# A change to a kernel

A Trainium2 kernel in raw Bass. Each change is traced through the code before it is run; then its result is given, and at the end why.

## The inputs

From the reference program:

~~~python
D_MODEL = 1024
BATCH = 1
SEQ = 512
DEPTH = 1
HEAD_DIM = 64
Q_BLOCK = 128
A_HEADS = 4
A_PATTERNS = ((128, 1), (512, 4), (2048, 16))
A_GROUPS = 3
A_WIDTH = A_HEADS * HEAD_DIM
B_HEADS = 4
B_WIDTH = B_HEADS * HEAD_DIM
IDX_HEADS = 4
IDX_DIM = 64
TOPK_MAX = 256
C_HEADS = 4
C_WIDTH = C_HEADS * HEAD_DIM
C_LORA_W = 32
C_LORA_A = 32
C_LORA_G = 64
C_LORA_V = 16
C_IN = 3 * C_WIDTH + C_LORA_W + C_LORA_A + C_LORA_G
C_GN_EPS = 64e-5
D_HEADS = 4
D_INNER = D_HEADS * HEAD_DIM
D_GROUPS = 2
D_STATE = 64
D_CONV = 4
D_CHUNK = 128
D_XBC = D_INNER + 2 * D_GROUPS * D_STATE
D_NORM_EPS = 1e-5
N_BRANCH = 4
BRANCH_WIDTH = 256
N_EXPERT_GROUPS = 4
EXPERTS_PER_GROUP = 8
N_EXPERTS = N_EXPERT_GROUPS * EXPERTS_PER_GROUP
TOP_K_EXPERTS = 2
D_EXPERT = 512
MOE_BLOCK = 128
LN_EPS = 1e-5
DEEPNORM_ALPHA = (2 * DEPTH) ** 0.25
DEEPNORM_BETA = (8 * DEPTH) ** -0.25
IN_WIDTH = sum(size for _, size in IN_SEGMENTS)
_first_inputs = first_inputs
_narrow_inputs = first_inputs
def setup_inputs(seed=0):
    out = dict(first_inputs(seed))
    for name, value in second_inputs(seed + 1).items():
        if name != "x":
            out[name + "_2"] = value
    return out
def setup_inputs(seed=0):
    import zlib
    import numpy as np
    out = dict(_drawn_inputs(seed))
    spreads = {}
    factors = {'ctx_2': 8.0,
     'c_ctx_2': 5.579,
     'b_ada_2': 8.0,
     'g_attn_2': 8.0,
     'w_in_2': 3.884,
     'g_qa_2': 8.0,
     'w_uq_2': 8.0,
     'g_kva_2': 8.0,
     'w_ukv_2': 6.491,
     'g_mla_q_2': 8.0,
     'g_mla_k_2': 8.0,
     'g_na_q_2': 8.0,
     'g_na_k_2': 8.0,
     'rpb_2': 8.0,
     'w_mla_o_2': 6.539,
     'w_na_o_2': 4.628,
     'w_out_2': 3.965,
     'g_mlp_2': 6.758}
    for name, (base, spread) in spreads.items():
        noise = np.random.default_rng([zlib.crc32(name.encode()), seed]).standard_normal(out[name].shape)
        drawn = base * np.exp(spread * noise) if base else spread * noise
        out[name] = jnp.asarray(drawn.astype(out[name].dtype))
    for name, factor in factors.items():
        out[name] = (out[name] * factor).astype(out[name].dtype)
    return out
~~~

## The kernel

This version passes the check below. Parts that the changes do not touch are left out, as marked.

~~~python
from contextlib import ExitStack
import concourse.bass as bass
from concourse import mybir
F32 = mybir.dt.float32
I32 = mybir.dt.int32
U32 = mybir.dt.uint32
ALU = mybir.AluOpType
ACT = mybir.ActivationFunctionType
AX = mybir.AxisListType.X
P = 128
BANK = 512
BANKS = 8
T = 512
TT = T // P
# ... lines 15 to 23 left out
A_W = A_H * HD
OFF_A = 0
OFF_B = OFF_A + 3 * A_G * A_W
# ... lines 27 to 42 left out
        self.nc, self.A, self.out, self.groups = nc, A, out, 0
# ... lines 44 to 49 left out
class Group:
    def __init__(self, pe, evac, on, tile=None, after=(), needs=(), other=None, pool="", reads=(), dma=False):
        self.dma, self.awaited = dma, None
        self.pe, self.evac, self.on, self.tile, self.other = pe, evac, on, tile, other
        self.after, self.needs, self.pool, self.reads = tuple(after), tuple(needs), pool, tuple(reads)
class Entry:
    def __init__(self, head, parts, n, turns, masks=None):
        self.head, self.parts, self.n, self.turns, self.masks = head, parts, n, turns, masks
class Quad:
    def __init__(self, steps, weigh, out, width):
        self.steps, self.weigh, self.out, self.width = steps, weigh, out, width
def on_scalar(eng):
    return isinstance(eng, bass.BassScalarEngine)
class Signals:
    def __init__(self, nc, stage):
        self._nc, self._stage, self._made = nc, stage, {}
    def __getitem__(self, name):
        if name not in self._made:
            self._made[name] = self._nc.alloc_semaphore(name=f"{self._stage}_{name}")
        return self._made[name]
    retired = []
    def close(self):
        self.retired.extend(self._made.values())
        if len(self.retired) > 100:
            self._nc.clear_and_free_semaphores(list(self.retired))
            self._nc.all_engine_barrier()
            self.retired.clear()
class Chain:
    def __init__(self, eng, sem):
        self.eng, self.sem, self.n = eng, sem, 0
    def __call__(self, ins):
        self.n += 1
        ins.then_inc(self.sem, 1)
        self.eng.wait_ge(self.sem, self.n)
    def post(self, ins):
        self.n += 1
        ins.then_inc(self.sem, 1)
class Stage:
    def __init__(self, nc, name):
        self.nc, self.name = nc, name
    def __enter__(self):
        self.ctx = ExitStack()
        self.sig = Signals(self.nc, self.name)
        return self
    def sb(self, name, shape, dt=F32):
        return self.ctx.enter_context(self.nc.sbuf_tensor(f"{self.name}_{name}", shape, dt))
    def __exit__(self, *e):
        if e[0] is None:
            self.sig.close()
        self.ctx.close()
# ... lines 100 to 102 left out
        self.tiles, self.groups_done = tiles, groups_done
# ... lines 104 to 116 left out
        _, k, n = self.tiles[i]
# ... lines 118 to 131 left out
def weight_tiles(w, c0, c1, width=BANK):
# ... lines 133 to 135 left out
def group(pe, evac, on, tile=None, after=(), needs=(), other=None, pool="", reads=(), dma=False):
    return Group(pe, evac, on, tile, after, needs, other, pool, reads, dma)
# ... lines 138 to 145 left out
ALL_BANKS = {"": [(b, 1) for b in range(BANKS)]}
PAIRED_BANKS = {"scores": [(0, 2), (2, 2)], "": [(b, 1) for b in range(4, BANKS)]}
def products(M, name, groups, tiles=0, pools=ALL_BANKS, extra=None):
    nc, W = M.nc, M.weights
    sig, base = Signals(nc, name), M.groups
    used = {pool: [] for pool in pools}
    moved = {"v": sig["moved_v"], "s": sig["moved_s"], "g": sig["moved_g"]}
    tally = {"v": 0, "s": 0, "g": 0}
    made = []
    for g in groups:
        if g.dma:
            g.landed = g.awaited or sig[f"landed{sum(x.dma for x in groups[:groups.index(g)])}"]
# ... lines 158 to 175 left out
        for on in "vsg":
# ... lines 177 to 182 left out
    with nc.Block() as block:
        @block.sync
        def _(sp):
            if extra and "sync" in extra:
                extra["sync"](sp)
            W.load(sp)
            if extra and "late" in extra:
                extra["late"](sp)
        @block.tensor
        def _(pe):
            seen = -1
            for g in made:
                if g.tile is not None and g.tile > seen:
                    W.arrived(pe, g.tile)
                    seen = g.tile
                if g.other is not None:
                    W.arrived(pe, g.other)
                wait_moves(pe, g.needs)
                if g.before:
                    pe.wait_ge(moved[g.before.on], g.before.count)
                g.pe(pe, g.bank).then_inc(W.groups_done, 1)
        def mover(eng, on):
            link = Chain(eng, sig["chain_" + on])
            for g in groups:
# ... lines 207 to 211 left out
                if g.dma:
                    g.evac(eng, None, link).then_inc(g.landed, 16)
                elif g.pe:
                    eng.wait_ge(W.groups_done, base + g.number + 1)
                    g.evac(eng, g.bank, link).then_inc(moved[on], 1)
                else:
                    g.evac(eng, None, link).then_inc(moved[on], 1)
            for g in groups:
                if g.dma and g.on == on and g.awaited is None:
                    eng.wait_ge(g.landed, 16)
        @block.vector
        def _(dve):
            mover(dve, "v")
        @block.scalar
        def _(act):
            mover(act, "s")
        @block.gpsimd
        def _(pool):
            if extra and "gpsimd" in extra:
                extra["gpsimd"](pool)
            if tally["g"]:
                mover(pool, "g")
    sig.close()
def move(eng, out, in_, scale=None):
    if on_scalar(eng):
        return eng.activation(out, in_, ACT.Copy, scale=1.0 if scale is None else scale)
    if scale is None:
        return eng.tensor_copy(out, in_)
    return eng.tensor_scalar(out, in_, scale, None, ALU.mult)
def matmuls(pe, out, pairs):
    for j, (lhsT, rhs) in enumerate(pairs):
        last = pe.matmul(out, lhsT, rhs, start=(j == 0), stop=(j == len(pairs) - 1))
    return last
def column_groups(M, tile, c0, width, xT, out, on="v", scale=None, rows=T, evac=None, needs=()):
    w = M.weights.view(tile)
    k = w.shape[1]
    groups = []
    for r0 in range(0, rows, BANK):
        n = min(BANK, rows - r0)
        def pe(pe_, bank, r0=r0, n=n):
            return matmuls(pe_, bank[0:width, 0:n],
                           [(w[:, j, c0:c0 + width], xT[:, j, r0:r0 + n]) for j in range(k)])
        def ev(eng, bank, link, r0=r0, n=n):
            if evac:
                return evac(eng, bank[0:width, 0:n], link, r0, n)
            return move(eng, out[:, r0:r0 + n], bank[0:width, 0:n], scale)
        groups.append(group(pe, ev, on, tile, needs=needs))
    return groups
def row_groups(M, tile, c0, width, xT, outs, on="vs", rows=T, evac=None, needs=()):
    w = M.weights.view(tile)
    k = w.shape[1]
    groups = []
    for t in range(rows // P):
        def pe(pe_, bank, t=t):
            return matmuls(pe_, bank[:, 0:width],
                           [(xT[:, j, t * P:(t + 1) * P], w[:, j, c0:c0 + width]) for j in range(k)])
        def ev(eng, bank, link, t=t):
            if evac:
                return evac(eng, bank[:, 0:width], link, t)
            return move(eng, outs(t), bank[:, 0:width])
        groups.append(group(pe, ev, on[t % len(on)], tile, needs=needs))
    return groups
def transposes(M, src, dst, rows, cols, on="vs", evac=None, needs=None):
    groups = []
    for j in range(cols):
        for t0 in range(0, rows, 4):
            n = min(4, rows - t0)
            def pe(pe_, bank, j=j, t0=t0, n=n):
                for t in range(n):
                    last = pe_.transpose(bank[:, t * P:(t + 1) * P], src(t0 + t, j), M.ident[:, :])
                return last
            def ev(eng, bank, link, j=j, t0=t0, n=n):
                if evac:
                    return evac(eng, bank[:, 0:n * P], link, j, t0, n)
                return move(eng, dst(j, t0, n), bank[:, 0:n * P])
            of = [g for t in range(t0, t0 + n) for g in needs[t]] if needs else ()
            groups.append(group(pe, ev, on[len(groups) % len(on)], needs=of))
    return groups
def attend(M, st, name, quads, heads, nk, chunks, bufs=None, pool="scores"):
    slots = 3
    S, PT = bufs or (st.sb(f"{name}_S", [P, slots, heads, nk]), st.sb(f"{name}_PT", [P, 2, 2, chunks, 2 * P]))
# ... lines 293 to 295 left out
    scale = st.sb(f"{name}_scale", [P, 4, heads])
    steps = [(q, x, entries) for q, quad in enumerate(quads) for x, entries in enumerate(quad.steps)]
    N = len(steps)
    masked = steps[0][2][0].masks is not None
    scored, maxed, exped, normed, turned, weighed = {}, {}, {}, {}, {}, {}
    def score(i):
        entries = steps[i][2]
        def pe(pe_, bank):
            for j in range(len(entries[0].parts)):
                for e, entry in enumerate(entries):
                    c0, q, k, n = entry.parts[j]
# ... lines 307 to 408 left out
def first_constants(M, st, pool):
    link = Chain(pool, st.sig["made"])
# ... lines 411 to 413 left out
        link(pool.affine_select(out=ap, in_=ap, compare_op=op, fill=fill_value, base=0, pattern=pattern,
                                channel_multiplier=1))
    fill(M.ident[:, :], 0.0)
    keep(M.ident[:, :], [[-1, P]], 1.0, ALU.not_equal)
    pool.sem_inc(st.sig["ident"], 1)
# ... lines 419 to 423 left out
def window_mask(M, small, sig, pool):
    nc, link = M.nc, Chain(pool, sig["windows"])
    def keep(ap, pattern, base, cm, fill_value):
        link(pool.affine_select(out=ap, in_=ap, compare_op=ALU.is_ge, fill=fill_value, base=base,
                                pattern=pattern, channel_multiplier=cm))
# ... lines 429 to 442 left out
    pool.dma_start(mask16, small[:, :, :].rearrange("p a n -> p (a n)")).then_inc(sig["mask_out"], 16)
# ... lines 444 to 448 left out
def load_x(M, st):
    sig, ada = st.sig, M.ada
    x_rows = M.mixed[:, :, :, :].rearrange("p i k n -> p (i k n)").rearrange("p (t d) -> p t d", t=TT)
# ... lines 452 to 455 left out
    def constants(pool):
        first_constants(M, st, pool)
        ada.constants(pool)
        pool.wait_ge(ada.sig["ada_b"], 16 * LAYERS)
    gs = transposes(M, lambda t, j: x_rows[:, t, j * P:(j + 1) * P],
                    lambda j, t0, n: M.xT[:, j, t0 * P:(t0 + n) * P], TT, DK)
# ... lines 462 to 466 left out
    gs[0].pe = first_pe
# ... lines 468 to 482 left out
    t0 = M.weights.taken
    nq = A_G * A_W
    gs = []
    for lo in range(0, 2 * nq, P):
        g, x = (lo % nq) // A_W, (lo % nq) // P
        dst, scale = (qT, HD ** -0.5) if lo < nq else (kT, None)
        def ev(eng, bank, link, r0, n, g=g, x=x, dst=dst, scale=scale):
# ... lines 490 to 496 left out
        tile, c0 = t0 + 9 + 3 * (g // 2), (g % 2) * A_W
# ... lines 498 to 514 left out
    gs, done = [], []
    for pair in range(2):
        for g, tiles in ((0, (0, 1)), (0, (2, 3)), (1, range(TT)), (2, range(TT))):
# ... lines 518 to 540 left out
            def exps(act, _, link, g=g, blocks=blocks, heads=heads):
                for h in heads:
                    for _, t, c, n in blocks:
                        s = S[:, h, c:c + n]
                        last = act.activation(s, s, ACT.Exp, bias=stats[:, g, t, h, 0:1],
                                              accum_out=stats[:, g, t, h, 1:2])
                return last
# ... lines 548 to 561 left out
    gs, out, in_ = [], [[], []], []
# ... lines 563 to 583 left out
    exped = group(None, lambda act, _, link: act.activation(e[:, :, :, :], e[:, :, :, :], ACT.Exp), "s",
                  after=(shifted,))
# ... lines 586 to 608 left out
    gs, weighed = [], []
    scales, turns = [], []
    for h in range(A_H):
        def scale(dve, _, link, h=h):
# ... lines 613 to 622 left out
        pair, side = h // 2, h % 2
# ... lines 624 to 636 left out
        def weigh(pe, bank, pair=pair):
# ... lines 638 to 654 left out
        weighed.append(group(weigh, lambda eng, bank, link, pair=pair: move(eng, oT[:, pair, :], bank), "v",
                             needs=turns[h - 1] + turns[h]))
# ... lines 657 to 659 left out
    t0 = M.weights.taken
    gs = []
# ... lines 662 to 696 left out
        def choose(dve, _, link, t=t, n=n):
# ... lines 698 to 718 left out
            block = sa.sb("block", [P, P])
            stats = sa.sb("stats", [P, A_G, TT, A_H, 2])
            factor = sa.sb("factor", [P, A_G, TT, A_H])
            small = sa.sb("small", [WIN, 3, 2 * WIN])
# ... lines 723 to 754 left out
        for pair in range(2):
# ... lines 756 to 777 left out
        link = Chain(pool, st.sig["masks"])
# ... lines 779 to 808 left out
        pair = sf.sb("pair", [P, 2])
# ... lines 810 to 828 left out
        masks = rwkv_masks(M, sf, upper, upper_eq, level, reset, heads, pair)
# ... lines 830 to 852 left out
                def _(dve):
                    link = Chain(dve, sig["chain"])
                    link(dve.memset(pc[:, :, 0:1], 0.0))
                    for c in range(7):
                        link(dve.tensor_tensor(mix[:, c, :], pc[:, c, 0:T], pc[:, c, 1:T + 1], ALU.subtract))
                        link(dve.scalar_tensor_tensor(mix[:, c, :], mix[:, c, :], mu[:, c:c + 1],
                                                      pc[:, c, 1:T + 1], ALU.mult, ALU.add))
# ... lines 860 to 899 left out
def rwkv_operands(M, steps, r, k, low, cols, lora, heads, pair, reset,
                  r_hat, a_hat, b_hat, k_hat, rk, decay, g_rows, bonus):
    nc, sig = M.nc, Signals(M.nc, "c_oper")
# ... lines 903 to 908 left out
    with nc.Block() as block:
# ... lines 910 to 953 left out
        def _(dve):
# ... lines 955 to 974 left out
            dve.sem_inc(sig["bonus_in"], 1)
# ... lines 976 to 991 left out
    nc, sig = M.nc, Signals(M.nc, "c_double")
    m = MT[:, :, :, :, :].rearrange("p a t h n -> p (a t h) n")
    inv = st.sb("inv", [P, 16, P])
    xT = st.sb("xT", [P, 16, P])
# ... lines 996 to 1031 left out
        def _(act):
            for lv in range(1, 6):
                for q in range(4):
                    if lv > 1:
                        act.wait_ge(sig["zxz_T"], 4 * (lv - 2) + q + 1)
                    act.wait_ge(sig["xz_made"], 4 * (lv - 1) + q + 1)
                    act.activation(four(xz, q), bank(q), ACT.Copy).then_inc(sig["xz"], 1)
# ... lines 1039 to 1073 left out
def rwkv_scan(M, st, r_hat, a_hat, decay, b_rows, k_rows, v_rows, NT, RBT, RKT, inv_T, y):
    nc, sig = M.nc, Signals(M.nc, "c_scan")
# ... lines 1076 to 1081 left out
    with nc.Block() as block:
        @block.tensor
        def _(pe):
            for c in range(NCH):
# ... lines 1086 to 1109 left out
                if c + 1 < NCH:
                    for h in range(4):
                        out = M.ps[:, 4 + par, h * HD:(h + 1) * HD]
                        two = slice((h // 2) * P, (h // 2 + 1) * P)
                        one = slice(h * HD, (h + 1) * HD)
# ... lines 1115 to 1120 left out
                for h in range(4):
                    out = M.ps[pb:pb + CH, 6 + par, h * HD:(h + 1) * HD]
                    one = slice(h * HD, (h + 1) * HD)
# ... lines 1124 to 1128 left out
        def _(act):
            for c in range(NCH):
                t, pb = c // 2, (c % 2) * CH
                act.wait_ge(sig["y_made"], c + 1)
                act.activation(y[pb:pb + CH, t, :], M.ps[pb:pb + CH, 6 + c % 2, 0:C_W], ACT.Copy
                               ).then_inc(sig["y"], 1)
# ... lines 1135 to 1166 left out
def rwkv_output(M, st, y, v_rows, g_rows, bonus):
    nc, A, sig = M.nc, M.A, Signals(M.nc, "c_norm")
# ... lines 1169 to 1181 left out
        def _(sp):
            sp.dma_start(gw[:, :], row_bcast(A["c_gn_w"][0], C_W)).then_inc(sig["gains"], 16)
            sp.dma_start(gb[:, :], row_bcast(A["c_gn_b"][0], C_W)).then_inc(sig["gains"], 16)
        @block.scalar
        def _(act):
            act.wait_ge(sig["var"], 1)
            act.activation(s[:, 1, :], s[:, 1, :], ACT.Sqrt, bias=eps[:, :], scale=1.0 / HD
                           ).then_inc(sig["std"], 1)
# ... lines 1190 to 1208 left out
    sig.close()
def branch_d(M, oT):
    nc, A = M.nc, M.A
    with Stage(nc, "ssm") as st:
        xbc = st.sb("xbc", [P, 4, T])
        silu_z = st.sb("silu_z", [P, TT, 256])
        x_rows = st.sb("x_rows", [P, TT, 256])
        xdt = st.sb("xdt", [P, TT, 256])
        y = st.sb("y", [P, TT, 256])
        dt_raw = st.sb("dt_raw", [4, T])
        small = st.sb("small", [4, 2])
        cw = st.sb("cw", [P, 4, 4])
        cb = st.sb("cb", [P, 4])
# ... lines 1222 to 1224 left out
        dtl = st.sb("dtl", [4, 2, T])
        dtl_rows = st.sb("dtl_rows", [P, 2, TT, 4])
        L_all = st.sb("L_all", [P, 4, T])
        with Stage(nc, "d_conv") as sc:
            pre = sc.sb("pre", [P, 4, T + 3])
            t0 = M.weights.taken
            def loads(sp):
                s = sc.sig["loads"]
                sp.dma_start(small[:, 0:1], A["d_dt_bias"].rearrange("o h -> h o")).then_inc(s, 16)
                sp.dma_start(small[:, 1:2], A["d_a_log"].rearrange("o h -> h o")).then_inc(s, 16)
                sp.dma_start(cw[:, :, :], A["d_conv_w"]).then_inc(s, 16)
                sp.dma_start(cb[:, :], A["d_conv_b"]).then_inc(s, 16)
                sp.dma_start(skip[:, :], row_bcast(A["d_skip"][0], 4)).then_inc(s, 16)
                sp.dma_start(nw[:, :], row_bcast(A["d_norm_w"][0], 256)).then_inc(s, 16)
# ... lines 1239 to 1262 stand in the diff
            mamba_output(M, so, y, silu_z, nw)
        products(M, "d_oT", transposes(M, lambda t, j: y[:, t, j * P:(j + 1) * P],
                                       lambda j, a, n: oT[:, j, a * P:(a + n) * P], TT, 2))
def dtl_turned(pe, M, dtl, bank):
    for a in range(2):
        for t in range(TT):
# ... lines 1269 to 1327 stand in the diff
    wts = st.sb("wts", [P, 2, TT, T])
    units = [(h, s) for h in range(4) for s in range(TT)]
    with nc.Block() as block:
        @block.tensor
        def _(pe):
            def outputs(pe, h):
                pe.wait_ge(sig["weights"], TT * (h + 1))
                pe.wait_ge(sig["xdt"], 1)
# ... lines 1336 to 1342 left out
            for i, (h, s) in enumerate(units):
# ... lines 1344 to 1346 left out
                pe.matmul(M.ps[:, i % 4, 0:n], xbc[g0:g0 + HD, 2, s * P:(s + 1) * P],
                          xbc[g0:g0 + HD, 3, s * P:T], start=True, stop=True).then_inc(sig["scores"], 1)
# ... lines 1349 to 1352 left out
        def _(act):
            for i, (h, s) in enumerate(units):
                n = T - s * P
                act.wait_ge(sig["gaps"], i + 1)
                act.activation(fade[:, i % 2, 0:n], fade[:, i % 2, 0:n], ACT.Exp).then_inc(sig["faded"], 1)
        @block.vector
        def _(dve):
            link = Chain(dve, sig["chain"])
            dt = dtl_rows[:, 0, :, :].rearrange("p t h -> p (t h)")
            dve.tensor_tensor(xdt[:, :, :].rearrange("p t (h n) -> p (t h) n", n=HD),
                              x_rows[:, :, :].rearrange("p t (h n) -> p (t h) n", n=HD),
                              dt.unsqueeze(2).to_broadcast([P, 16, HD]), ALU.mult).then_inc(sig["xdt"], 1)
            def gaps(i):
# ... lines 1366 to 1369 left out
                dve.tensor_scalar(fade[:, i % 2, 0:n], L_all[:, h, s * P:T], dtl_rows[:, 1, s, h:h + 1], 0.0,
                                  ALU.subtract, ALU.min).then_inc(sig["gaps"], 1)
# ... lines 1372 to 1395 left out
    nc, sig = M.nc, Signals(M.nc, "d_norm")
# ... lines 1397 to 1402 left out
        def _(act):
            act.wait_ge(sig["var"], 1)
            act.activation(s[:, 0, :], s[:, 0, :], ACT.Sqrt, bias=eps[:, :], scale=1.0 / P
                           ).then_inc(sig["std"], 1)
        @block.vector
        def _(dve):
            link = Chain(dve, sig["chain"])
            link(dve.memset(eps[:, :], 1e-5))
            link(dve.tensor_tensor(y[:, :, :], y[:, :, :], silu_z[:, :, :], ALU.mult))
            link(dve.tensor_tensor(sq[:, :, :], yg, yg, ALU.mult))
            dve.tensor_reduce(s[:, 0, :], sq[:, :, :], AX, ALU.add).then_inc(sig["var"], 1)
            dve.wait_ge(sig["std"], 1)
            link(dve.reciprocal(s[:, 1, :], s[:, 0, :]))
            link(dve.tensor_tensor(yg, yg, s[:, 1, :].unsqueeze(2).to_broadcast([P, 8, P]), ALU.mult))
            link(dve.tensor_tensor(y[:, :, :], y[:, :, :], nw[:, :].unsqueeze(1).to_broadcast([P, TT, 256]),
                                   ALU.mult))
    sig.close()
def merge_groups(M, tile_of, xT, oT, merged, sg, tmp, tiles, needs=(), free=()):
# ... lines 1421 to 1474 left out
def merge(M, name, xT, oT, merged):
    with Stage(M.nc, name) as st:
# ... lines 1477 to 1480 left out
        S = four_sums(st.sb("rows", [P, TILE]))
        made = row_sums(row_quarters(xT), S)
# ... lines 1483 to 1485 left out
def half_transposes(M, src, dst, r, on="vs", needs=(), after=(), evac=None):
    gs = []
    for j in range(0, DK, 2):
        def pe(pe_, bank, j=j):
# ... lines 1490 to 1494 left out
        def ev(eng, bank, link, j=j):
# ... lines 1496 to 1505 left out
def row_sums(a, S, after=()):
    a11, a12, a21, a22 = a
    one = group(None, lambda dve, _, link: dve.tensor_tensor(S[0], a21, a22, ALU.add), "v", after=after)
    two = group(None, lambda dve, _, link: dve.tensor_tensor(S[1], S[0], a11, ALU.subtract), "v", after=(one,))
# ... lines 1510 to 1517 left out
def seven(M, ta, tb, a, S, made, R, p1, out, done=None, after=None, free=()):
# ... lines 1519 to 1521 left out
    made = made or [()] * 4
    old = after or [()] * 2
    def product(x, left, right, ev, on, needs, after=()):
# ... lines 1525 to 1527 left out
    def pair(left, right, ev, on, needs, after=lambda x: ()):
        return [product(x, left, right, lambda eng, bank, link, x=x: ev(eng, bank, link, x), on, needs, after(x))
                for x in range(2)]
    def right(i, reads, after=()):
# ... lines 1532 to 1543 left out
    def sums(i):
        return made[i] if isinstance(made[i], tuple) else (made[i],)
# ... lines 1546 to 1562 left out
    one = pair(a11, b11, lambda act, bank, link, x: act.activation(p1[x], bank, ACT.Copy), "s", (), lambda x: old[x])
# ... lines 1564 to 1586 left out
        sig = st.sig
        with nc.Block() as block:
            @block.sync
            def _(sp):
                sp.dma_start(g[:, 0, :], row_bcast(gain, D)).then_inc(sig["gains"], 16)
                sp.dma_start(g[:, 1, :], row_bcast(bias, D)).then_inc(sig["gains"], 16)
            @block.scalar
            def _(act):
                act.wait_ge(sig["stats"], 1)
                act.activation(rs[:, :], mv[:, :, 1], ACT.Sqrt, bias=eps[:, :]).then_inc(sig["std"], 1)
# ... lines 1597 to 1627 left out
        self.sig = st.sig
def mixer_out(M, merged, route):
    nc, A, C = M.nc, M.A, M.context
    with Stage(nc, "wout") as st:
        sig = st.sig
# ... lines 1633 to 1635 left out
        S = four_sums(merged[:, :, :].rearrange("p t d -> p (t d)"))
        R = two_sums([st.sb(f"right{i}", [P, TILE // 2])[:, :] for i in range(2)])
        parts = st.sb("parts", [P, 2, 5, BANK])
        t0 = M.weights.taken
        M.early = t0 + 2
# ... lines 1641 to 1654 left out
        made = row_sums(a, S, tuple(top + rest))
        out, ends, _ = seven(M, t0, t0 + 1, a, S, made, R, [parts[:, x_, 4, :] for x_ in range(2)],
                             lambda x_, i, j: parts[:, x_, 2 * i + j, :], done)
# ... lines 1658 to 1691 left out
        gs = top + out[0] + out[1] + rest + made + [gained] + work + out[2] + out[3] + out[5] + turned
# ... lines 1693 to 1702 left out
    A, C, sig = M.A, M.context, st.sig
# ... lines 1704 to 1749 left out
        link = Chain(pool, sig["made"])
# ... lines 1751 to 1760 left out
        link(pool.affine_select(out=strict[:, :], in_=strict[:, :], compare_op=ALU.is_gt, fill=0.0,
                                base=0, pattern=[[1, P]], channel_multiplier=-1))
# ... lines 1763 to 1796 left out
    def exps(act, _, link):
        link.post(act.activation(ge[:, :, :], ge[:, :, :], ACT.Exp))
        return act.activation(s[:, 5, :], s[:, 5, :], ACT.Exp)
# ... lines 1800 to 1851 left out
        sig, W = st.sig, M.weights
# ... lines 1853 to 1859 left out
        t0, base, pairs = W.taken, M.groups, NE // 2
        turned, gs = [], []
# ... lines 1862 to 1866 left out
        sc = st.ctx.enter_context(Stage(nc, "ctx"))
# ... lines 1868 to 1952 left out
    nc, A, sig, ds = M.nc, M.A, st.sig, bass.ds
# ... lines 1954 to 1966 left out
        def _(sp):
            def body(n):
                e = sp.value_load(route.expert[0:1, ds(n, 1)], min_val=0, max_val=NE - 1)
                for name, buf, w, width in (("g", wg, "e_gate", FF), ("u", wu, "e_up", FF), ("d", wd, "e_down", D)):
                    sp.wait_ge(sig[f"{name}_done"], n + 1)
                    sp.dma_start(buf.rearrange("p (k n) -> p k n", n=width),
                                 A[w][0, ds(e, 1)].rearrange("o (p k) n -> p (o k) n", p=P)
                                 ).then_inc(sig[f"{name}_in"], 16)
            blocks(sp, body)
        @block.gpsimd
        def _(pool):
            used = pool.value_load(route.expert[0:1, SPARE:SPARE + 1], min_val=0, max_val=SPARE)
            for n in range(1, SPARE):
                with pool.If(used > n):
                    pool.wait_ge(sig["x_turned"], n)
                    pool.indirect_dma_start(out=xg, out_offset=None, in_=M.x1,
                                            in_offset=bass.IndirectOffsetOnAxis(idx[:, NE // 2 + n:NE // 2 + n + 1], 0)
                                            ).then_inc(sig["x_in"], 16)
# ... lines 1985 to 2043 left out
        def _(dve):
            def body(n):
                dve.wait_ge(sig["x_turned"], n + 1)
                dve.wait_ge(sig["u_done"], n + 1)
                dve.tensor_copy(xgT.rearrange("p m n -> p (m n)"), x_ps).then_inc(sig["x_moved"], 1)
                dve.wait_ge(sig["silus"], n + 2)
                dve.wait_ge(sig["u_done"], n + 2)
                dve.wait_ge(sig["h_turned"], n + 1)
                dve.tensor_tensor(h, sg, u_ps, ALU.mult).then_inc(sig["h"], 1)
            dve.sem_inc(sig["x_moved"], 1)
            dve.sem_inc(sig["h"], 1)
            blocks(dve, body)
def combine_groups(M, st, x, yg, loaded):
    A, route, sig = M.A, M.route, st.sig
# ... lines 2058 to 2089 left out
    work, made, before = [], [], None
    weighed = [group(None, lambda eng, _, link, t=t: weigh(eng, t), "v") for t in range(TT)]
    for t in range(TT):
        sums = group(None, lambda eng, _, link, t=t: add(eng, link, t), "v", after=(weighed[t],))
        root = group(None, lambda eng, _, link, t=t: eng.activation(
            rs[:, t:t + 1], mv[:, t, 1:2], ACT.Sqrt, bias=M.ln_eps[:, :]), "s", after=(sums,))
        last = group(None, lambda eng, _, link, t=t: normalise(eng, link, t), "v", after=(root,))
        work += [sums, root] + ([before] if before else [])
        before = last
# ... lines 2099 to 2117 left out
    tiles = []
# ... lines 2119 to 2134 left out
        self.bufs, self.last = bufs, ()
def rms_groups(M, st, name, x, tiles, heads, d, gain=None, rope=None, made=None, load=None, out=None, share=None,
               rope_tmp=None, lags=(0, 1, 1, 2, 2), chunks=None):
# ... lines 2138 to 2140 left out
    sq, before = [b[:, 0:heads * d] for b in share.bufs], share.last
# ... lines 2142 to 2162 left out
        last = dve.tensor_tensor(oh, xh, rs[:, t, :].unsqueeze(2).to_broadcast([P, heads, d]), ALU.mult)
# ... lines 2164 to 2262 left out
def with_ada(M, gs, t0, n, on="v"):
    out, late = [], []
    for j in range(n):
        mine = [g for g in gs if g.tile == t0 + 3 * j]
        out += mine[:1] + late + mine[1:]
        before, late = (late[0:1], late[1:2]), []
        for x in range(2):
            if M.ada.made < 12 * LAYERS:
                sums, picked = M.ada.pair(M, t0 + 3 * j + 1 + x, before[x], on)
                out.append(sums)
                late.append(picked)
    return out + late
# ... lines 2275 to 2925 left out
def layer_output(M, layers, l, hT, y):
    L, last, W = layers[l], l == LAYERS - 1, M.weights
    with Stage(M.nc, f"out{l}") as st:
# ... lines 2929 to 2935 left out
        S = four_sums(flat[:, 2 * TILE:3 * TILE])
# ... lines 2937 to 3031 left out
def context_sections(M, st, tile):
# ... lines 3033 to 3044 left out
    S = rows[:, 0:3 * CTX].rearrange("p (s h n) -> p s h n", s=3, h=1)
# ... lines 3046 to 3054 left out
    def load(sp):
        for t in range(TC):
            sp.dma_start(x[:, t, :], A["ctx_2"][0][t * P:(t + 1) * P, :]).then_inc(sig[f"x{t}"], 16)
        for i, (name, l) in enumerate((("g_attn_2", 0), ("g_mlp_2", 0), ("g_attn_2", 1))):
            sp.dma_start(g[:, i, :], A[name][l]).then_inc(sig["small"], 16)
        for i, (name, l) in enumerate((("g_mla_q_2", 0), ("g_mla_k_2", 0), ("g_mla_k_2", 1))):
            sp.dma_start(head_gain[:, i, :], row_bcast(A[name][l], QK)).then_inc(sig["small"], 16)
        sp.dma_start(low_gain[:, 0:6], A["g_qa_2"][0]).then_inc(sig["small"], 16)
        for l in range(2):
            sp.dma_start(low_gain[:, 6 + 2 * l:8 + 2 * l], A["g_kva_2"][l]).then_inc(sig["small"], 16)
        for i, (name, l) in enumerate((("g_na_q_2", 0), ("g_na_k_2", 0), ("g_na_k_2", 1))):
            for p0 in (0, HD):
                sp.dma_start(na_gain[p0:p0 + HD, i:i + 1], A[name][l].rearrange("n -> n ()")
                             ).then_inc(sig["small"], 16)
    def gains(dve, _, link):
        dve.wait_ge(sig["small"], 15 * 16)
# ... lines 3071 to 3084 left out
    def latent_rows(l, t):
# ... lines 3086 to 3090 left out
        turned = transposes(M, lambda t, j: ckv[:, t, j * P:(j + 1) * P], None, TC, 2, needs=[(a,) for a in low],
                            evac=lambda eng, bank, link, j, a, n: scaled(
# ... lines 3093 to 3113 left out
    def near_rows(l, i, x_, xT, work, made):
        return transposes(M, lambda t, j: x_[:, t, j * P:(j + 1) * P], None, TC, 4, needs=[(a,) for a in made],
                          evac=lambda eng, bank, link, j, a, n: scaled(eng, xT[:, j, :], bank, na_gain[:, i:i + 1]))
    def attention(name, parts, vs, out, at):
        PT = ins[:, at:at + 4 * TC * CTX].rearrange("p (a b c n) -> p a b c n", a=2, b=2, c=TC)
        quads = []
        for pair in range(MH // 2):
            steps = []
# ... lines 3122 to 3141 left out
    turned = transposes(M, lambda t, j: q[:, t, j * P:(j + 1) * P], None, TC, 6, needs=[(a,) for a in cq_made],
                        evac=lambda eng, bank, link, j, a, n: scaled(eng, cqT[:, j, :], bank, low_gain[:, j:j + 1]))
# ... lines 3144 to 3181 left out
    outs = [row_groups(M, tile(15 + half), 0, BANK, hT, None, on="v", rows=CTX, needs=merged_T,
                       evac=lambda eng, bank, link, t, half=half: ev(eng, bank, link, t, half)) for half in range(2)]
# ... lines 3184 to 3195 left out
    for k in range(4):
# ... lines 3197 to 3211 left out
        for half in range(2):
            sums = row_groups(M, tile(19 + 4 * k + half), 0, BANK, hidden[k % 2], None, on="v", rows=CTX, needs=made,
                              evac=lambda eng, bank, link, t, half=half: ev2(eng, bank, link, t, half))
# ... lines 3215 to 3222 left out
def late_context(M, st):
# ... lines 3224 to 3249 left out
    turned = transposes(M, lambda t, j: ckv[:, t, j * P:(j + 1) * P], None, TC, 2, on="s", needs=[(a,) for a in low],
                        evac=lambda eng, bank, link, j, a, n: column(eng, bank, ckvT[:, j, :], j))
# ... lines 3252 to 3270 left out
    nk_turned = transposes(M, lambda t, j: nk[:, t, j * P:(j + 1) * P], None, TC, 4, on="s",
                           needs=[(a,) for a in nk_made],
                           evac=lambda eng, bank, link, j, a, n: column(eng, bank, nkT[:, j, :], 2))
# ... lines 3274 to 3279 left out
def by_slot(sections, places, slots):
    out = [[] for _ in range(slots)]
    for i, section in enumerate(sections):
        end = places[i + 1] if i + 1 < len(places) else slots - 1
        held = max([j for j, g in enumerate(section) if g.tile is not None], default=-1) + 1
# ... lines 3285 to 3289 left out
def second_block(M):
    nc, A = M.nc, M.A
    with Stage(nc, "layers") as st:
        layers = [Layer(M.mod[l]) for l in range(LAYERS)]
        for l, L in enumerate(layers):
# ... lines 3295 to 3299 left out
        for l, L in enumerate(layers):
            with Stage(nc, f"mix{l}") as sm:
# ... lines 3302 to 3305 left out
def program(nc, A, out):
    M = Machine(nc, A, out)
    with ExitStack() as ctx:
        def sb(name, shape, dt=F32):
            return ctx.enter_context(nc.sbuf_tensor(name, shape, dt))
        M.ps = ctx.enter_context(nc.psum_tensor("ps", [P, BANKS, BANK], F32))
        ring = sb("ring", [P, RING, TILE])
        w_in = A["w_in"][0]
        branch = weight_tiles(w_in, 0, OFF_B)
        branch += weight_tiles(w_in, OFF_B, OFF_C)
        branch += weight_tiles(w_in, OFF_C, OFF_DZ)
# ... lines 3317 to 3324 stand in the diff
            tiles += g + weight_tiles(A["w_branch"][0, n], 0, D, D)
        tiles += weight_tiles(A["w_out"][0], 0, D)
        context = context_tiles(A)
        tiles += [context[i] for i in EARLY[:3]]
        for what, n in deep_order()[0]:
            if what == "ctx":
                tiles.append(context[n])
                continue
            w, width = A["e_" + what], D if what == "down" else FF
# ... lines 3334 to 3338 left out
        for name, rows, n in (("ctx_k", QK, MH * CTX), ("ctx_v", P, TC * MH * HD), ("ctx_nk", P, 4 * CTX),
                              ("ctx_nv", P, TC * NA_W)):
            pair = [nc.dram_tensor(f"{name}{l}", [rows, n], F32).ap() for l in range(LAYERS)]
# ... lines 3342 to 3351 left out
        M.scratch_L = nc.dram_tensor("scratch_L", [4, T], F32).ap()
# ... lines 3353 to 3421 left out
~~~

## The check

Each version is built for the chip and then run in the instruction-level simulator with its race detector on. The run must end, and the outputs must be finite and agree with the reference within bounds. A version can fail by a data race, a semaphore race, a deadlock, NaN or inf, wrong values, a read of memory that it has not written, or a refusal by the build. The simulator fills memory that was never written with NaN and refuses most reads of bytes that still belong to an earlier tile.

## Change 1, to the kernel above

~~~diff
--- before.py
+++ after.py
@@ -1239,24 +1239,38 @@
                 sp.wait_ge(s, 6 * 16)
             def masks(pool):
                 link = Chain(pool, sc.sig["masks"])
+                link(pool.memset(pre[:, :, 0:3], 0.0))
+                pool.sem_inc(sc.sig["padded"], 1)
                 link(pool.memset(mask[:, :], 1.0))
                 link(pool.affine_select(out=mask[:, :], in_=mask[:, :], compare_op=ALU.is_ge, fill=0.0,
                                         base=0, pattern=[[1, P]], channel_multiplier=-1))
-                link(pool.memset(pre[:, :, 0:3], 0.0))
-            gs = row_groups(M, t0, 0, 256, M.xT, None, on="s", evac=lambda eng, bank, link, t:
-                            eng.activation(silu_z[:, t, :], bank, ACT.Silu))
-            for c in range(4):
-                gs += column_groups(M, t0 + 3 * (c // 2), (256 + c * P) % BANK, P, M.xT, pre[:, c, 3:T + 3], "v")
-            gs += column_groups(M, t0 + 3, 256, 4, M.xT, dt_raw[:, :], "v")
-            products(M, "d_in", with_ada(M, gs, t0, 2), tiles=6, extra={"sync": loads, "gpsimd": masks})
-            mamba_conv(M, pre, cw, cb, xbc, dt_raw, small, dtl)
-        products(M, "d_rows",
-                 transposes(M, lambda c, t: xbc[:, c, t * P:(t + 1) * P], lambda t, c0, n: x_rows[:, t, :],
-                            2, TT)
-                 + [group(lambda pe, bank: dtl_turned(pe, M, dtl, bank),
-                          lambda eng, bank, link: eng.tensor_copy(
-                              dtl_rows[:, :, :, :].rearrange("p a t h -> p (a t h)"), bank[:, 0:32]), "v")],
-                 extra={"sync": lambda sp: spread_L(sp, M, st, dtl, L_all)})
+            z = row_groups(M, t0, 0, 256, M.xT, None, on="s", evac=lambda eng, bank, link, t:
+                           eng.activation(silu_z[:, t, :], bank, ACT.Silu))
+            c = [column_groups(M, t0 + x // 2, (256 + x * P) % BANK, P, M.xT, pre[:, x, 3:T + 3], "v")[0]
+                 for x in range(4)]
+            raw = column_groups(M, t0 + 1, 256, 4, M.xT, dt_raw[:, :], "v")[0]
+            conv, silu = conv_groups(M, sc, pre, cw, cb, xbc, c)
+            dt = step_groups(M, sc, dt_raw, small, dtl, raw)
+            x_turned = transposes(M, lambda a, t: xbc[:, a, t * P:(t + 1) * P], lambda t, a, n: x_rows[:, t, :],
+                                  2, TT, needs=[(g,) for g in silu[0:2]])
+            dtl_made = group(lambda pe, bank: dtl_turned(pe, M, dtl, bank),
+                             lambda eng, bank, link: eng.tensor_copy(
+                                 dtl_rows[:, :, :, :].rearrange("p a t h -> p (a t h)"), bank[:, 0:32]),
+                             "v", needs=dt[-1:])
+            L_out = group(None, lambda pool, _, link: pool.dma_start(M.scratch_L, dtl[:, 1, :]), "g",
+                          after=dt[-1:], dma=True)
+            L_in = group(None, lambda pool, _, link: pool.dma_start(
+                L_all[:, :, :].rearrange("p h t -> p (h t)"),
+                bass.AP(M.scratch_L.tensor, M.scratch_L.offset, [[0, P], [1, 4 * T]])), "g", after=(L_out,), dma=True)
+            sums, picked = [], []
+            for n in range(4):
+                a, b = M.ada.pair(M, t0 + 2 + n, picked[n - 2:n - 1] if n >= 2 else ())
+                sums.append(a)
+                picked.append(b)
+            gs = [c[0], conv[0], silu[0], c[1], conv[1], silu[1], c[2], conv[2], silu[2], c[3], raw, *dt[0:2],
+                  conv[3], dt[2], silu[3], z[0], dt[3], *z[1:], dt[4], L_out, L_in, *x_turned]
+            gs += [sums[0], sums[1], picked[0], dtl_made, sums[2], picked[1], sums[3], picked[2], picked[3]]
+            products(M, "d_in", gs, tiles=6, extra={"sync": loads, "gpsimd": masks})
         with Stage(nc, "d_ssd") as ss:
             mamba_ssd(M, ss, xbc, x_rows, dtl_rows, L_all, xdt, mask, skip, y)
         with Stage(nc, "d_out") as so:
@@ -1269,59 +1283,50 @@
             last = pe.transpose(bank[:, (a * TT + t) * 4:(a * TT + t) * 4 + 4], dtl[:, a, t * P:(t + 1) * P],
                                 M.ident[0:4, 0:4])
     return last
-def spread_L(sp, M, st, dtl, L_all):
-    sp.dma_start(M.scratch_L, dtl[:, 1, :]).then_inc(st.sig["L_out"], 16)
-    sp.wait_ge(st.sig["L_out"], 16)
-    sp.dma_start(L_all[:, :, :].rearrange("p h t -> p (h t)"),
-                 bass.AP(M.scratch_L.tensor, M.scratch_L.offset, [[0, P], [1, 4 * T]])
-                 ).then_inc(st.sig["L_in"], 16)
-    sp.wait_ge(st.sig["L_in"], 16)
-def mamba_conv(M, pre, cw, cb, xbc, dt_raw, small, dtl):
-    nc, sig = M.nc, Signals(M.nc, "d_conv1")
-    with Stage(nc, "d_dt") as st:
-        s = st.sb("s", [4, 5, T])
-        x, e, u, d, ln = (s[:, i, :] for i in range(5))
-        one = st.sb("one", [4, T])
-        with nc.Block() as block:
-            @block.vector
-            def _(dve):
-                link = Chain(dve, sig["chain"])
-                dve.tensor_scalar(x, dt_raw[:, :], small[:, 0:1], None, ALU.add).then_inc(sig["x"], 1)
-                for c in range(4):
-                    link(dve.tensor_scalar(xbc[:, c, :], pre[:, c, 0:T], cw[:, c, 0:1], cb[:, c:c + 1],
-                                           ALU.mult, ALU.add))
-                    for w in range(1, 4):
-                        link(dve.scalar_tensor_tensor(xbc[:, c, :], pre[:, c, w:w + T], cw[:, c, w:w + 1],
-                                                      xbc[:, c, :], ALU.mult, ALU.add))
-                dve.sem_inc(sig["conv"], 1)
-                dve.wait_ge(sig["exp"], 2)
-                link(dve.tensor_scalar(u, e, 1.0, None, ALU.add))
-                dve.tensor_scalar(d, u, 1.0, None, ALU.subtract).then_inc(sig["u"], 1)
-                dve.wait_ge(sig["u"], 1)
-                dve.wait_ge(sig["ln"], 1)
-                link(dve.tensor_scalar(u, d, 0.0, None, ALU.is_equal))
-                link(dve.tensor_scalar(d, d, 1e-30, None, ALU.max))
-                link(dve.reciprocal(d, d))
-                link(dve.tensor_tensor(ln, ln, d, ALU.mult))
-                link(dve.tensor_tensor(ln, ln, u, ALU.add))
-                link(dve.tensor_tensor(ln, ln, e, ALU.mult))
-                link(dve.scalar_tensor_tensor(dtl[:, 0, :], x, 0.0, ln, ALU.max, ALU.add))
-                link(dve.tensor_scalar(small[:, 1:2], small[:, 1:2], -1.0, None, ALU.mult))
-                link(dve.tensor_scalar(ln, dtl[:, 0, :], small[:, 1:2], None, ALU.mult))
-                link(dve.memset(one[:, :], 1.0))
-                link(dve.tensor_tensor_scan(dtl[:, 1, :], one[:, :], ln, 0.0, ALU.mult, ALU.add))
-            @block.scalar
-            def _(act):
-                act.activation(small[:, 1:2], small[:, 1:2], ACT.Exp).then_inc(sig["exp"], 1)
-                act.wait_ge(sig["x"], 1)
-                act.activation(e, x, ACT.Abs).then_inc(sig["abs"], 1)
-                act.wait_ge(sig["abs"], 1)
-                act.activation(e, e, ACT.Exp, scale=-1.0).then_inc(sig["exp"], 1)
-                act.wait_ge(sig["u"], 1)
-                act.activation(ln, u, ACT.Ln).then_inc(sig["ln"], 1)
-                act.wait_ge(sig["conv"], 1)
-                act.activation(xbc[:, :, :], xbc[:, :, :], ACT.Silu).then_inc(sig["silu"], 1)
-        sig.close()
+def conv_groups(M, st, pre, cw, cb, xbc, made):
+    def conv(dve, link, c):
+        if c == 0:
+            dve.wait_ge(st.sig["loads"], 6 * 16)
+            dve.wait_ge(st.sig["padded"], 1)
+        last = dve.tensor_scalar(xbc[:, c, :], pre[:, c, 0:T], cw[:, c, 0:1], cb[:, c:c + 1], ALU.mult, ALU.add)
+        for w in range(1, 4):
+            link(last)
+            last = dve.scalar_tensor_tensor(xbc[:, c, :], pre[:, c, w:w + T], cw[:, c, w:w + 1], xbc[:, c, :],
+                                            ALU.mult, ALU.add)
+        return last
+    convs = [group(None, lambda dve, _, link, c=c: conv(dve, link, c), "v", after=(made[c],)) for c in range(4)]
+    return convs, [group(None, lambda act, _, link, c=c: act.activation(xbc[:, c, :], xbc[:, c, :], ACT.Silu), "s",
+                         after=(convs[c],)) for c in range(4)]
+def step_groups(M, st, dt_raw, small, dtl, made):
+    s = st.sb("s", [4, 5, T])
+    x, e, u, d, ln = (s[:, i, :] for i in range(5))
+    one = st.sb("one", [4, T])
+    def exps(act, link):
+        act.wait_ge(st.sig["loads"], 6 * 16)
+        link.post(act.activation(small[:, 1:2], small[:, 1:2], ACT.Exp))
+        link(act.activation(e, x, ACT.Abs))
+        return act.activation(e, e, ACT.Exp, scale=-1.0)
+    def sums(dve, link):
+        link(dve.tensor_scalar(u, e, 1.0, None, ALU.add))
+        return dve.tensor_scalar(d, u, 1.0, None, ALU.subtract)
+    def steps(dve, link):
+        link(dve.tensor_scalar(u, d, 0.0, None, ALU.is_equal))
+        link(dve.tensor_scalar(d, d, 1e-30, None, ALU.max))
+        link(dve.reciprocal(d, d))
+        link(dve.tensor_tensor(ln, ln, d, ALU.mult))
+        link(dve.tensor_tensor(ln, ln, u, ALU.add))
+        link(dve.tensor_tensor(ln, ln, e, ALU.mult))
+        link(dve.scalar_tensor_tensor(dtl[:, 0, :], x, 0.0, ln, ALU.max, ALU.add))
+        link(dve.tensor_scalar(small[:, 1:2], small[:, 1:2], -1.0, None, ALU.mult))
+        link(dve.tensor_scalar(ln, dtl[:, 0, :], small[:, 1:2], None, ALU.mult))
+        link(dve.memset(one[:, :], 1.0))
+        return dve.tensor_tensor_scan(dtl[:, 1, :], one[:, :], ln, 0.0, ALU.mult, ALU.add)
+    biased = group(None, lambda dve, _, link: dve.tensor_scalar(x, dt_raw[:, :], small[:, 0:1], None, ALU.add), "v",
+                   after=(made,))
+    exped = group(None, lambda act, _, link: exps(act, link), "s", after=(biased,))
+    summed = group(None, lambda dve, _, link: sums(dve, link), "v", after=(exped,))
+    logged = group(None, lambda act, _, link: act.activation(ln, u, ACT.Ln), "s", after=(summed,))
+    return [biased, exped, summed, logged, group(None, lambda dve, _, link: steps(dve, link), "v", after=(logged,))]
 def mamba_ssd(M, st, xbc, x_rows, dtl_rows, L_all, xdt, mask, skip, y):
     nc, sig = M.nc, Signals(M.nc, "d_ssd1")
     fade = st.sb("fade", [P, 2, T])
@@ -3317,8 +3322,9 @@
         branch += weight_tiles(w_in, OFF_DZ, OFF_GATES)
         turns = weight_tiles(A["w_ada_2"][0], 0, 6 * D) + weight_tiles(A["w_ada_2"][1], 0, 6 * D)
         tiles = []
-        for j, t in enumerate(branch):
+        for j, t in enumerate(branch[:-2]):
             tiles += [t] + turns[2 * j:2 * j + 2]
+        tiles += branch[-2:] + turns[-4:]
         slots = [RING] * (len(tiles) + RING)
         for n in range(4):
             g = weight_tiles(w_in, OFF_GATES + n * D, OFF_GATES + (n + 1) * D)
~~~

### Trace

1. Hunks in order.
 - `masks`: the memset of `pre[:, :, 0:3]` goes first, followed by `pool.sem_inc(sc.sig["padded"], 1)`.
 - `d_in`: the product groups, convolution, step size, transposes, `dtl_rows` and the L broadcast become one list. It touches `pre`, `xbc`, `dt_raw`, `small`, `dtl`, `x_rows`, `L_all`, `scratch_L`, tiles t0..t0+5, and `landed0/1`.
 - `spread_L` and `mamba_conv` go; `conv_groups` and `step_groups` replace them, with `s` and `one` now in stage `d_conv`.
 - `program`: the last two branch tiles become adjacent, and four ada tiles follow them.

2. Tile order. Each ada row has 6·1024/512 = 12 tiles, so `turns` holds 24. Branch tiles are 2304 columns → 5; B 3·256 + 256 + 64 + 4 = 1092 → 3; C 896 → 2; D 256 + 512 + 4 = 772 → 2. The total is 12. The loop over `branch[:-2]` takes turns 0..19 and `turns[-4:]` is 20..23. Nothing is lost or doubled, and the list length stays 36, so `slots` is unchanged. The B width is summed from the constants. It agrees with `made < 12 * LAYERS`, which 12 branch tiles with two turns each just reach.

3. Tile indices. For x = 0..3, `t0 + x // 2` gives t0, t0, t0+1, t0+1, and columns 256, 384, 0, 128. `raw` takes columns 256:260 of t0+1, which is 260 wide (772−512). Ada pairs take t0+2..t0+5. `tiles=6` still matches.

4. PE tile waits. PE order is c0, c1 (t0), c2, c3, raw (t0+1), z0..z3 (t0), x_turned, then the ada and dtl work. After c2 `seen` is t0+1, so z makes no arrival wait, but c0 already waited for t0. Does t0 get overwritten before z3? The release calculation stands in omitted lines; nothing printed contradicts a release at the last user.

5. List as a topological order. conv[c] follows c[c], and silu[c] follows conv[c]. `dt[0:2]` (biased, exped) follows raw; dt[2] follows conv3; dt[3] follows z0; dt[4] follows z. L_out follows dt[4], and L_in follows L_out. x_turned follows silu0 and silu1. Every named dependency is earlier in the one list, and each engine walks that list in order. Bank reuse through `g.before` also points backwards. No cycle forms: ACT at exped waits for biased on DVE, and DVE before biased waits only for products, `loads`, `padded` and its own earlier work.

6. External waits. Sync issues six loads, 96 in all, before `W.load`; DVE conv0 and ACT exps wait for 96. Pool waits on its chain at 1 before `sem_inc` of `padded`, so the bytes have landed. DVE waits for both in conv0, ahead of biased, which reads `small[:, 0:1]`. Later convs read pads 0:3 behind the same wait. The evacuations write `pre[:, x, 3:T+3]`, disjoint from the pads.

7. Convolution on DVE. Three taps follow the first op. `link(last)` runs before taps 1, 2 and 3, so each in-place read of `xbc` has a semaphore wait, as the Trainium skill's VectorE page requires for a same-engine read after write. The last tap returns and gets `moved_v`. Silu waits through `after`. In the old code one Silu covered all chunks; four chunk ops cover the same bytes.

8. Step size. ACT: `link.post` takes n to 1 and Abs via `link` takes n to 2, so the wait for 2 covers both; Exp on `e` follows. DVE sums: u is linked, d is returned and counted. Ln waits for that count. `steps` waits for Ln, which waited for d, which waited for exped, which waited for x. Each of d, u, e, x and `small[:, 1:2]` is therefore complete. u is overwritten only after Ln has read it. Every step inside is linked, including `one`, before the scan. `dtl[:, 0]` was linked and `dtl[:, 1]` is counted.

9. Transposes. `transposes(..., 2, TT)` has rows 2 and cols 4: four groups, n = 2, `needs[0]` and `needs[1]` being silu0 and silu1. Destination `x_rows[:, t, :]` is 256 wide, equal to `n * P`. `dtl_made` fills 2·4·4 = 32 columns and needs dt[4]. It evacuates by `tensor_copy` on "v", a legal PSUM read.

10. Ada. `picked[n - 2:n - 1]` gives picked0 for n = 2 and picked1 for n = 3; the old `before[x]` gave the same pairs. In the list picked0 precedes sums2 and picked1 precedes sums3. The call omits `on`; the signature of `pair` is left out. Its four calls bring the made count from 20 to 24, as before.

11. L through DRAM. `L_out` writes `scratch_L` from `dtl[:, 1, :]`, and `L_in` reads it with step 0 over 128 partitions and 2048 contiguous elements. Both are plain fp32 copies, legal from GpSimd. The Trainium skill's DMA page says two DMAs on one queue are not ordered, so L_in must wait for L_out's full 16. `landed0` and `landed1` are separate, and `after=(L_out,)` asks for that wait; its lowering is in the omitted lines of `mover`. At the end `eng.wait_ge(g.landed, 16)` holds Pool until L_all has landed.

12. Does Pool run these at all? The call is `if tally["g"]: mover(pool, "g")`, and the DMA branch increments `landed`, not `moved`. If the tally counts only moves and no other group is on "g", both DMAs are skipped and `L_all` would be read unwritten in `fade`. The counting lines are left out. The passing code already carries `dma` and `awaited` groups, so this stays unresolved and is the main open risk.

13. Space. `pre` plus `s` (10240 bytes) plus `one` (2048) was already the nested peak inside `d_conv`; the sum is equal. `mask` keeps its linked writes before the block ends.

14. Weighing. No printed line gives a race, a missing wait or a wrong index. The riskiest new access is the read of `L_all` after the Pool DMAs, closed by the final `eng.wait_ge(g.landed, 16)` provided the mover runs. If it fails, an unwritten `L_all` is the likeliest form. The forecast is a pass.

Verdict before the run: it passes the check (chance of passing: 70 in 100).

### Result

The version read memory that it had not written, or went out of bounds.

~~~text
RuntimeError: Attempt to read data for sbuf tensor ssm_L_all (id: 96) accessed memory that's potentially conflicting with
  - c_first_big (line 95, 
~~~

## Trying a fix

Step 12 found it. The read of `ssm_L_all` meets bytes last owned by `c_first_big`; the message is cut after "line 95". Likely `tally["g"]` stays 0 for `L_out` and `L_in`, so Pool skips both. The guard must also count DMA groups.

~~~diff
--- before.py
+++ after.py
@@ -230,5 +230,5 @@
             if extra and "gpsimd" in extra:
                 extra["gpsimd"](pool)
-            if tally["g"]:
+            if any(g.on == "g" for g in groups):
                 mover(pool, "g")
     sig.close()
~~~

`mover` now runs on Pool for any list with a group on "g", so `L_out` and `L_in` are issued and Pool waits for 16 on each `landed` semaphore before the block ends. `L_all` is then written before `fade` reads it. The new risk is the left-out lowering of `after=(L_out,)` and the waits of `mover`, which run here for two DMAs in a chain. No space or tile count changes, so a pass is likely. Chance of passing: 85 in 100.

The patched version passed the check.

The passing run bears out the skipped mover; that `tally["g"]` stays at 0 was a guess at left-out lines, marked "likely", and it now follows from the result: the patch changes what is built only where that count is 0 and a group is on `"g"`. The patched version was not run on a chip. The patch cures the fault: both DMAs and their waits are emitted, and the move to Pool is kept. It gives up nothing that the change set out to do. The run also bears out the order of `L_in` behind `L_out`, in the simulator.

## Why change 1 failed

The rule that decides the case comes from the check: most SBUF reads may not meet bytes that still belong to an earlier tensor. A tensor is only safe to read once its writer has been emitted and is ordered ahead of the read. Here both the writes and the closing `eng.wait_ge(g.landed, 16)` sit inside the guarded mover, and no other engine waits on those semaphores, so nothing hangs. The read in `dve.tensor_scalar(fade[:, i % 2, 0:n], L_all[:, h, s * P:T], ...` is likely the reported one.

Before the change, `spread_L` ran from the sync extra, outside this guard. A chip would be harmed too, by the code: the decay terms would come from leftover bytes.

The trace in hindsight. Step 12 reached the place and named the outcome, then left it "unresolved" while step 14 forecast a pass. The printed code leaned the other way: `g.evac(eng, None, link).then_inc(g.landed, 16)` leaves `moved[on]` alone, `tally` has the same three keys as `moved`, and no non-DMA group of the new list whose engine is printed is on `"g"` (the default engine of `M.ada.pair` is left out). Step 12's remark that the passing code "already carries `dma` and `awaited` groups" helps only if such a group ran on Pool with no counted move; nothing printed shows one.

Step 11 took the final wait for granted although it sits inside the guarded `mover`, and step 14 rested on that same line, adding only "provided the mover runs", the condition that failed.

Step 2's "B 3·256 + 256 + 64 + 4" is an inference from the constants, as it says; the B segment's width itself is not printed. Step 13 puts `pre` beside 12288 bytes of `s` and `one`, which agrees with the old nesting, but names no limit.

To carry over. When work moves onto an engine whose body is emitted only under a counter, check that the moved groups raise that counter, or that the guard tests for them in another way; DMA groups that signal their own semaphore may leave it at zero, and then neither the writes nor their waits are emitted.
